# A change to a kernel

A Trainium2 kernel in raw Bass. Each change is traced through the code before it is run; then its result is given, and at the end why.

## The inputs

From the reference program:

~~~python
D_MODEL = 1024
BATCH = 1
SEQ = 512
DEPTH = 1
DEC_BATCH = 8
DEC_SEQ = 4
PAST_LEN = 1024
PAGE_SIZE = 128
HEAD_DIM = 64
CONV_CH = D_MODEL // 4
WINDOWS = (128, 512, 2048)
DILATIONS = (1, 4, 16)
N_DIL_GROUPS = len(WINDOWS)
HEADS_PER_GROUP = (D_MODEL - CONV_CH) // (N_DIL_GROUPS * HEAD_DIM)
N_ATTN_HEADS = N_DIL_GROUPS * HEADS_PER_GROUP
ATTN_WIDTH = N_ATTN_HEADS * HEAD_DIM
N_STEPS = WINDOWS[0] // DILATIONS[0]
N_KEYS = N_STEPS + 1
BLK = 128
CONV_K = 3
N_BUCKETS = 32
MAX_DISTANCE = WINDOWS[-1]
N_EXPERTS = 64
TOP_K = 8
N_ROUTE_GROUPS = 8
TOPK_GROUPS = 4
D_EXPERT = D_MODEL // 4
ROUTED_SCALE = 2.5
MOE_CHUNK = 512
RMS_EPS = 1e-6
N_PROJ = 3 * ATTN_WIDTH + 3 * CONV_CH
kernel_name = 'hymba_dilated_swa_shortconv_moe_step'
~~~

The reference program's inputs, by name, type and shape:

~~~text
x_prompt: float32 [1, 512, 1024]
x_sample: float32 [8, 4, 1024]
c_prompt: float32 [1, 1024]
c_sample: float32 [8, 1024]
cache_k_w128: float32 [1, 8, 128, 4, 64]
cache_v_w128: float32 [1, 8, 128, 4, 64]
cache_k_w512: float32 [1, 8, 512, 4, 64]
cache_v_w512: float32 [1, 8, 512, 4, 64]
cache_k_w2048: float32 [1, 8, 1024, 4, 64]
cache_v_w2048: float32 [1, 8, 1024, 4, 64]
state_conv: float32 [1, 8, 2, 256]
rel_bias: float32 [32, 12]
norm1_g: float32 [1, 1024]
norm2_g: float32 [1, 1024]
w_ada: float32 [1, 1024, 6144]
b_ada: float32 [1, 6144]
w_in: float32 [1, 1024, 3072]
q_norm_g: float32 [1, 64]
k_norm_g: float32 [1, 64]
conv_w: float32 [1, 3, 256]
w_o: float32 [1, 1024, 1024]
w_router: float32 [1, 1024, 64]
b_router: float32 [1, 64]
w_gate_e: float32 [1, 64, 1024, 256]
w_up_e: float32 [1, 64, 1024, 256]
w_down_e: float32 [1, 64, 256, 1024]
w_gate_s: float32 [1, 1024, 256]
w_up_s: float32 [1, 1024, 256]
w_down_s: float32 [1, 256, 1024]
~~~

## The kernel

This version passes the check below. Parts that the changes do not touch are left out, as marked.

~~~python
from contextlib import ExitStack
import numpy as np
import concourse.bass as bass
from concourse import mybir
F32 = mybir.dt.float32
BF16 = mybir.dt.bfloat16
I32 = mybir.dt.int32
ALU = mybir.AluOpType
ACT = mybir.ActivationFunctionType
AX = mybir.AxisListType.X
P = 128
D = 1024
KD = D // P
SEQ = 512
DIL = 4
PT_ = SEQ // DIL
B = 8
T = 4
NS = B * T
NTOK = SEQ + NS
TILES = 5
SAMPLE = 4
ORDER = [4, 0, 1, 2, 3]
TAIL = [0, 1, 2, 3, 4]
G = 3
H = 4
DH = 64
GW = H * DH
AW = G * GW
CC = 256
TOP = 8
NE = 64
FE = 256
NPROJ = 3 * AW + 3 * CC
WB = (128, 512, 1024)
DILS = (1, 4, 16)
STEPS = 128
NEG = -1.0e30
EPS = 1e-6
SEC = 6 * D
ADA_W = 2048
ADA_R = SEC // ADA_W
ADA_C = ADA_W // 512
PJ_W = 384
WO_W = (384, 384, 256)
RING = 3
KB = 3
VB = 7
SLOT = KD * PJ_W
NVEC = 9
VL = 2 * P
KEYS = (128, 128, 64)
SEG = tuple(k + NS for k in KEYS)
SOFF = (0, SEG[0], SEG[0] + SEG[1])
SW = sum(SEG)
HROW = D + 2 * NE
ET = 3
ROLES = 16
QUART = NE // ROLES
CAPS = (160, 128, 128) + (96,) * 5 + (64,) * 8
UNIT = 64
EXTRA = 6
NU = ROLES * EXTRA
ITERS = QUART + EXTRA
FAR = 1024.0
PLACES = (((1, 0, 128, 0),),
# ... lines 67 to 76 left out
NT = len(PLACES)
def blocks(t):
    step = 128 if len(PLACES[t]) == 1 else 64 if PLACES[t][1][1] == 64 else 32
    return [(c, lo + o, lo + o + step) for c, lo, hi, _ in PLACES[t] for o in range(0, hi - lo, step)]
SERVED = []
for _t in range(NT):
    SERVED += sorted({c for c, _, _, _ in PLACES[_t]} - set(SERVED))
BEGUN = [min(t for t in range(NT) if any(p[0] == c for p in PLACES[t])) for c in SERVED]
ENDED = [max(t for t in range(NT) if any(p[0] == c for p in PLACES[t])) for c in SERVED]
WB_N = 4
GROUPS = ((0, 1, 2), (3, 4, 5), (6, 7, 8), (9, 10))
SLOT_STEP = {1: (2, 0), 4: (3, 0), 6: (0, 1), 9: (1, 1)}
XB_N = 4
YB_N = 3
def filled(t, n):
    return t // n, len(range(t % n, NT, n))
def bucket(dist):
    if dist < 16:
        return dist
    large = 16 + int(np.float32(np.log(np.float32(dist) / np.float32(16))) / np.float32(np.log(2048 / 16))
                     * np.float32(16))
    return min(large, 31)
CST = {}
# ... lines 100 to 105 left out
CSTW = _off
def constants():
    c = np.zeros((P, CSTW), np.float32)
    def put(name, a):
        o, w = CST[name]
        c[:, o:o + w] = a
# ... lines 112 to 182 left out
KSEG = (((0, 0, 256), (1, 256, 384)), ((1, 0, 128), (2, 128, 384)))
def row_writes():
    out, total, sample_q = [], [0, 0, 0], 0
    for z in range(20):
        sample = ORDER[z % 5] == SAMPLE
        if z < 10:
            sample_q += 16 * sample
            out.append(("q", sample_q) if sample else (None, 0))
        else:
            total[z % 3] += 16 if sample else 32
            out.append((z % 3, total[z % 3]))
    return out, total
KN_OUT, KOUT = row_writes()
WIDE = [(g, b) for g in (1, 2) for b in range(B)]
VUNITS = [WIDE[0]]
# ... lines 198 to 200 left out
SPV = []
for _g, _b in VUNITS:
    SPV.append((SPV[-1] if SPV else 0) + (T if _g else 1))
COPY_ROWS = (32, 128, 256)
COPY_UNITS = (1, 2, 3, 4, 5, 6, 7, 30, 32, 34)
COPY_STEPS = range(4, 18, 2)
CONV = 2
HALF = SEQ // 2
CONV_PARTS = 4
def pj_done(z):
    return z + 1 + 3 * min(z // 5 + 1, 6)
def wo_done(u):
    return u + 1 + 3 * (u // 5 + 1)
# ... lines 214 to 228 left out
def build(nc, a, out):
# ... lines 230 to 233 left out
    mods_d = nc.dram_tensor("mods_d", [1 + B, SEC], F32, kind="Internal").ap()
    new_d = nc.dram_tensor("new_d", [3, NS, AW], F32, kind="Internal").ap()
    bias_d = nc.dram_tensor("bias_d", [G * H, NVEC * VL], F32, kind="Internal").ap()
    h2_d = nc.dram_tensor("h2_d", [NTOK, HROW], F32, kind="Internal").ap()
    own_d = nc.dram_tensor("own_d", [NTOK * TOP, D], F32, kind="Internal").ap()
    none_d = nc.dram_tensor("none_d", [YB_N, D], F32, kind="Internal").ap()
# ... lines 240 to 248 left out
    with ExitStack() as ctx:
        mem = ctx.enter_context(nc.sbuf_tensor("mem", [P, 53100], F32))
        top = [0]
        def take(n):
            top[0] += n
            assert top[0] <= 53100, top[0]
            return top[0] - n
        def at(off, *dims, parts=P):
            n = int(np.prod(dims))
            v = mem[0:parts, off:off + n]
            if len(dims) == 2:
                v = v.rearrange("p (a b) -> p a b", a=dims[0])
            elif len(dims) == 3:
                v = v.rearrange("p (a b c) -> p a b c", a=dims[0], b=dims[1])
            return v
        def tensor(*dims, parts=P):
            return at(take(int(np.prod(dims))), *dims, parts=parts)
        def sem(name):
            return ctx.enter_context(nc.semaphore(name))
# ... lines 268 to 275 left out
        m_cv = take(3204)
        ring = [at(m_ring + SLOT * i, SLOT) for i in range(RING)]
        ring += [at(m, ADA_W) for m in (m_mod, m_mod + ADA_W, m_qk + NVEC * VL, m_qk + NVEC * VL + ADA_W, m_cv,
                                        m_vr + 512, m_att)]
        x_t = tensor(TILES, D)
        hT = at(m_hT, KD, NTOK)
        catT = at(m_hT, KD, NTOK)
        qT, kT = at(m_qk, 6, NTOK), at(m_qk + 6 * NTOK, 6, NTOK)
        h2T = at(m_qk, KD, NTOK)
        hs = at(m_qk + KD * NTOK, 2, NTOK)
        v_r = at(m_vr, TILES, AW)
        kn = [at(m_kn + PJ_W * i, PJ_W) for i in range(3)]
# ... lines 288 to 316 left out
        def const(name, parts=P, w=None):
            o, width = CST[name]
            return cst[0:parts, o:o + (w or width)]
# ... lines 320 to 344 left out
        h2_row = [at(m_att + D * i, D) for i in range(2)]
        sg = at(m_cv, 2, NTOK)
        wd = at(m_hT, 2, D)
        shared_t = [at(m_vr + 512 * i, 512) for i in range(2)]
        RW = TILES * NE
# ... lines 350 to 373 left out
        yo = [at(m_cv + D * i, D) for i in range(YB_N)]
        sge, hh = at(m_vr, FE), at(m_vr + FE, FE)
        he = at(m_kn + HROW, 2, P)
        oneh = at(m_smp + 6 * D, TILES * ET * P // 2).bitcast(BF16).rearrange("p (k n) -> p k n", k=TILES)
        m_gu, m_dn = (m_hT, m_smp, m_ring, m_ring + 4 * D), (m_smp + 4 * D, m_mod, m_mod + 2 * D, m_qk)
        wgu = [at(m, 2, KD, FE) for m in m_gu]
        wdn = [at(m, 2, D) for m in m_dn]
        back = [at(m, D) for m in [m_ring + D * i for i in range(8)] + [m_hT + 2 * D + D * i for i in range(6)] + [
            m_qk + 5440, m_vr + D] + [m_kn + D * i for i in range(18)]]
        stack = at(m_vr + 2 * D, NS)
        def row_of(j, e):
            if TAIL[j] != SAMPLE:
                return back[TOP * j + e]
            return back[TOP * j + e // 4][NS * (e % 4):NS * (e % 4 + 1), :]
# ... lines 388 to 392 left out
        pb = [ctx.enter_context(nc.psum_tensor(f"pb{i}", [P, 512], F32)) for i in range(8)]
        s_cst, s_tables, s_in, s_x = sem("s_cst"), sem("s_tables"), sem("s_in"), sem("s_x")
        s_ring = [sem(f"s_ring{i}") for i in range(len(ring))]
        s_set, s_csig, s_cs = sem("s_set"), sem("s_csig"), sem("s_cs")
        s_cT = sem("s_cT")
# ... lines 398 to 423 left out
        s_h2w = [sem(f"s_h2w{i}") for i in range(2)]
        s_lg, s_rz, s_sc, s_su, s_sg, s_hs, s_ysh, s_M, s_G, s_gw, s_rT, s_meta = (
            sem(n) for n in ("s_lg", "s_rz", "s_sc", "s_su", "s_sg", "s_hs", "s_ysh", "s_M", "s_G", "s_gw",
                             "s_rT", "s_meta"))
        s_route, s_pick = sem("s_route"), sem("s_pick")
        s_take = sem("s_take")
        s_g2, s_j = sem("s_g2"), sem("s_j")
        s_oneh, s_im, s_ix, s_tp, s_xa, s_xd, s_gc, s_gu, s_si, s_hm, s_th, s_ht, s_dn, s_ya, s_yd, s_pair, s_sum = (
            sem(n) for n in ("s_oneh", "s_im", "s_ix", "s_tp", "s_xa", "s_xd", "s_gc", "s_gu", "s_si",
                             "s_hm", "s_th", "s_ht", "s_dn", "s_ya", "s_yd", "s_pair", "s_sum"))
        s_yo = [sem(f"s_yo{i}") for i in range(YB_N)]
        s_ga = [sem(f"s_ga{i}") for i in range(XB_N)]
        s_wgu, s_wdn = ([sem(f"s_w{q}{i}") for i in range(WB_N)] for q in ("gu", "dn"))
        s_lrow, s_fin, s_yout = sem("s_lrow"), sem("s_fin"), sem("s_yout")
        s_yf = s_ring[0:2 * TILES]
        block = ctx.enter_context(nc.Block())
        items, slots_of = ring_items()
        def previous_in_slot(n):
            same = [m for m in range(n) if slots_of[m] == slots_of[n]]
            return same[-1] if same else None
        landed = []
        for n, (kind, i) in enumerate(items):
            before = previous_in_slot(n)
            landed.append((0 if before is None else landed[before]) + 16)
        copies = []
        for caches, dsts in ((k_cache, k_sample), (v_cache, v_sample)):
            for g in range(G):
                per = (B, 2, 1)[g]
                for b in range(0, B, per):
                    dst = dsts[g][0, b:b + per].rearrange("b w h d -> b (w h d)")[:, 0:(WB[g] - T) * GW]
                    src = caches[g][0, b:b + per].rearrange("b w h d -> b (w h d)")[:, T * GW:]
                    copies.append((dst.rearrange("b (x n) -> x b n", x=COPY_ROWS[g]),
                                   src.rearrange("b (x n) -> x b n", x=COPY_ROWS[g])))
        def ring_uses(kind, i):
            return items.index((kind, i))
        def ada_after(c):
            return (1, 3) if c < 6 else (0, 1)
        def tok(j):
            return slice(P * j, P * j + (NS if j == SAMPLE else P))
        def nt(j):
            return NS if j == SAMPLE else P
        def chunked(row):
            return row.rearrange("p (k q) -> p k q", k=KD)
        def strided(row):
            return row.rearrange("p (q k) -> p k q", k=KD)
        def sc_row(n):
            return n // B, n % B
        def shared_samples(f, q):
            return pb[6][:, 64 * q:64 * q + NS] if f else pb[2 + q][:, 0:NS]
        def evac_count(z):
            return (s_pjq, z + 1) if z < 20 else (s_pjv, z - 19) if z < 34 else (s_cmul, z - 33)
        @block.sync
        def _(eng):
            eng.dma_start(crow[0:1, :], a["c_prompt"]).then_inc(s_in, 16)
            eng.dma_start(crow[1:1 + B, :], a["c_sample"]).then_inc(s_in, 16)
            eng.dma_start(rows19[0:16, :], a["state_conv"].rearrange("z b j c -> (z b j) c")).then_inc(s_in, 16)
            eng.dma_start(rows19[16:19, :], a["conv_w"].rearrange("z j c -> (z j) c")).then_inc(s_in, 16)
            eng.dma_start(rows8[:], a["norm1_g"].rearrange("z (k p) -> (z k) p", p=P)).then_inc(s_in, 16)
            eng.dma_start(b_rows[:], b_ada).then_inc(s_in, 16)
            eng.dma_start(cst[:], a["k_cst"]).then_inc(s_cst, 16)
            for r in range(DIL):
                eng.dma_start(x_t[:, r, :], xp[r]).then_inc(s_x, 16)
            eng.dma_start(x_t[0:NS, SAMPLE, :], xs).then_inc(s_x, 16)
            for n, (kind, i) in enumerate(items):
                if previous_in_slot(n) is not None:
                    k0, i0 = items[previous_in_slot(n)]
                    if k0 == "ada":
                        eng.wait_ge(s_ada, i0 + 1)
                    elif k0 == "proj":
                        eng.wait_ge(s_pj, pj_done(5 * i0 + 4 if i0 < 6 else 32 + 3 * (i0 - 6)))
                    else:
                        eng.wait_ge(s_wo, wo_done(5 * i0 + 4))
                slot = ring[slots_of[n]]
                if kind == "ada":
                    if slots_of[n] == 9:
                        eng.wait_ge(s_cT, 1)
                    dst, src = slot[:, 0:ADA_W], w_ada[:, i % KD, ADA_W * (i // KD):ADA_W * (i // KD + 1)]
                elif kind == "proj":
                    dst = slot.rearrange("p (k n) -> p k n", k=KD)
                    src = w_in[:, :, PJ_W * i:PJ_W * (i + 1)]
                elif kind == "wo":
                    dst = slot[:, 0:KD * WO_W[i]].rearrange("p (k n) -> p k n", k=KD)
                    src = w_o[:, :, sum(WO_W[:i]):sum(WO_W[:i + 1])]
                else:
                    dst = slot[:, 0:KD * FE].rearrange("p (k n) -> p k n", k=KD)
                    src = a["w_gate_s" if kind == "sgate" else "w_up_s"].rearrange("z (p k) n -> p (z k) n", p=P)
                eng.dma_start(dst, src).then_inc(s_ring[slots_of[n]], 16)
            for j, tt in enumerate(ORDER):
                eng.wait_ge(s_h2, j + 1)
                eng.dma_start(h2_d[tok(tt), 0:D], h2_row[j % 2][0:nt(tt), :]).then_inc(s_h2w[j % 2], 16)
            eng.wait_ge(s_G, 1)
            eng.wait_ge(s_j, 10)
            eng.dma_start(h2_d[0:SEQ, D:HROW].rearrange("(k p) n -> p k n", p=P), r_gd[:, 0:SAMPLE, :]).then_inc(s_gw, 16)
            eng.dma_start(h2_d[SEQ:NTOK, D:HROW], r_gd[0:NS, SAMPLE, :]).then_inc(s_gw, 16)
            def expert(q, i):
                c = SERVED[q]
                at_ = bass.ds(ITERS * c + i, 1) if not isinstance(i, int) else slice(ITERS * c + i, ITERS * c + i + 1)
                return eng.value_load(meta[0:1, at_], min_val=0, max_val=NE - 1)
            def gate_up_free(q, i):
                eng.wait_ge(s_gu, NT * i + ENDED[q - WB_N] + 1 - (NT if q < WB_N else 0))
            def down_free(q, i):
                eng.wait_ge(s_dn, 2 * NT * i + 2 * ENDED[q - WB_N] + 2 - (2 * NT if q < WB_N else 0))
            def load_gu(q, e):
                for p, name in ((0, "w_gate_e"), (1, "w_up_e")):
                    eng.dma_start(wgu[q % WB_N][:, p], a[name][0, bass.ds(e, 1)].rearrange("e (p k) f -> p (e k) f", p=P)
                                  ).then_inc(s_wgu[q % WB_N], 16)
            def load_dn(q, e):
                eng.dma_start(wdn[q % WB_N], a["w_down_e"][0, bass.ds(e, 1)].rearrange("e (p k) n -> p (e k) n", p=P)
                              ).then_inc(s_wdn[q % WB_N], 16)
# ... lines 533 to 540 left out
            load_dn(2, e2)
            eng.wait_ge(s_su, 4)
            load_gu(2, e2)
            load_gu(3, e3)
# ... lines 545 to 582 left out
        def _(eng):
# ... lines 584 to 594 left out
            def mods_out(r):
                for c in range(ADA_C):
                    c0 = ADA_W * r + 512 * c
                    eng.dma_start(mods_d[:, c0:c0 + 512], msb[32 * c:32 * c + 1 + B, :]).then_inc(s_modw, 16)
            def bcast(dst, sec, sample):
                src = mods_d[1:1 + B, D * sec:D * (sec + 1)] if sample else mods_d[0:1, D * sec:D * (sec + 1)]
                if sample:
                    for t in range(T):
                        yield dst[t:NS:T, :], src
                else:
                    yield dst, src.to_broadcast([P, D])
# ... lines 606 to 615 left out
            def bias_table(h):
                for g, v0, nv in ((0, 0, 7), (1, 7, 1), (2, 8, 1)):
                    src = bass.AP(tensor=bias_d.tensor, offset=((g * H + h) * NVEC + v0) * VL,
                                  ap=[[1, P], [VL, nv], [1, P]])
                    eng.dma_start(tb[h % 2][:, v0:v0 + nv, :], src).then_inc(s_tb[h % 2], 16)
# ... lines 621 to 638 left out
            def values(n):
                g, b = VUNITS[n]
                if n >= VB:
                    eng.wait_ge(s_spv, SPV[n - VB])
                w = KEYS[g]
                rows = v_cache[g][0, b].rearrange("(l r) h d -> l (r h d)", r=DILS[g])
                eng.dma_start(v_buf[n % VB][0:w, 0:(GW if g == 0 else D)], rows[0:w, 0:(GW if g == 0 else D)]
                              ).then_inc(s_vb[n % VB], 16)
# ... lines 647 to 689 left out
            def gather(t):
                eng.indirect_dma_start(out=xg[t % XB_N][:], out_offset=None, in_=h2_d,
                                       in_offset=bass.IndirectOffsetOnAxis(ap=ix[:, t:t + 1], axis=0),
                                       bounds_check=NTOK - 1, oob_is_err=False).then_inc(s_ga[t % XB_N], 16)
            def scatter(t):
                eng.indirect_dma_start(out=own_d, out_offset=bass.IndirectOffsetOnAxis(ap=iy[:, t:t + 1], axis=0),
                                       in_=yo[t % YB_N][:], in_offset=None,
                                       bounds_check=NTOK * TOP - 1, oob_is_err=False).then_inc(s_yo[t % YB_N], 16)
# ... lines 698 to 700 left out
            for t in range(3):
                gather(t)
            eng.wait_ge(s_su, 4)
            eng.wait_ge(s_hs, 2)
            eng.memset(xg[3][:], 0.0).then_inc(s_set, 1)
# ... lines 706 to 735 left out
        def _(eng):
# ... lines 737 to 792 left out
            for c in range(8):
                for j, tt in enumerate(ORDER if c < 6 else range(3)):
# ... lines 795 to 814 left out
                    elif z < 34:
                        eng.wait_ge(s_pj, pj_done(z))
                        dst = (uT, gT)[(z - 30) // 2][:, z % 2, :]
                        eng.activation(dst[:, 0:HALF], pb[z % 2][:, 0:HALF], ACT.Copy)
                        eng.activation(dst[:, HALF:NTOK], pb[2 + z % 2][:, 0:NTOK - HALF], ACT.Copy).then_inc(s_pjv, 1)
                    if 1 <= z <= 20:
                        if z == 1:
# ... lines 822 to 875 left out
                    eng.activation(pT_t[i][:, 0:512], pb[4][:, :], ACT.Copy).then_inc(s_T, 1)
                    eng.wait_ge(s_Tp, 2 * u)
                    eng.activation(pT_t[i][:, 512:768], pb[5][:, 0:256], ACT.Copy).then_inc(s_T, 1)
            eng.wait_ge(s_fold, len(WIDE))
            for hh in range(2):
                o = pb[7][DH * hh:DH * (hh + 1), 0:384].rearrange("p (q s n) -> p s q n", q=6, s=2)[:, hh]
                eng.activation(catT[DH * hh:DH * (hh + 1), 0:6, SEQ:NTOK], o, ACT.Copy).then_inc(s_sO, 1)
            for i in range(3):
                eng.wait_ge(s_kout[i], KOUT[i])
            eng.wait_ge(s_vout, 16 * (DIL * G + 1))
            for kv, dsts in ((1, k_sample), (2, v_sample)):
                for g in range(G):
                    eng.dma_start(dsts[g][0, :, WB[g] - T:, :, :].rearrange("b t h d -> b t (h d)"),
                                  new_d[kv].rearrange("(b t) n -> b t n", t=T)[:, :, GW * g:GW * (g + 1)]
                                  ).then_inc(s_newrows, 16)
            for copy in copies[copied + len(COPY_STEPS):]:
                eng.dma_start(*copy).then_inc(s_caches, 16)
            for j, tt in enumerate(ORDER):
                eng.wait_ge(s_x1, 10 + j + 1)
                if j:
                    eng.wait_ge(s_ss2, j)
                eng.activation(junk[0:nt(tt), :], x_t[0:nt(tt), tt, :], ACT.Square,
                               accum_out=ss2[0:nt(tt), tt:tt + 1]).then_inc(s_ss2, 1)
                eng.wait_ge(s_var2, j + 1)
                eng.activation(rs2[0:nt(tt), tt:tt + 1], ss2[0:nt(tt), tt:tt + 1], ACT.Sqrt).then_inc(s_sd2, 1)
            eng.wait_ge(s_rz, 1)
            def sigmoid(j):
                tt = ORDER[j]
                eng.wait_ge(s_lg, j + 1)
                eng.activation(r_sc[0:nt(tt), NE * tt:NE * (tt + 1)], pb[4 + j % 2][0:nt(tt), 0:NE], ACT.Sigmoid
                               ).then_inc(s_sc, 1)
            for j, tt in enumerate(ORDER):
                n = nt(tt)
                for half in range(2):
                    eng.wait_ge(s_h2p, 2 * j + half + 1)
                    eng.activation(h2T[:, 4 * half:4 * half + 4, tok(tt)],
                                   pb[2 + half][:, 0:4 * n].rearrange("p (k n) -> p k n", k=4),
                                   ACT.Copy).then_inc(s_h2T, 1)
                if j:
                    sigmoid(j - 1)
            sigmoid(TILES - 1)
            for f in range(2):
                if f:
                    eng.wait_ge(s_route, 2)
                    eng.activation(rT[:, 0:512], pb[4][0:NE, :], ACT.Copy)
                    eng.activation(rT[:, 512:TILES * P], pb[5][0:NE, 0:P], ACT.Copy).then_inc(s_rT, 1)
                eng.wait_ge(s_su, 2 * f + 1)
                eng.activation(sg[:, f, 0:SEQ], pb[4 * f][:, :], ACT.Silu)
                eng.activation(sg[:, f, SEQ:NTOK], shared_samples(f, 0), ACT.Silu).then_inc(s_sg, 1)
            def x_evac(m):
                eng.wait_ge(s_tp, 2 * m + 1)
                eng.activation(xT[:, 0:4, :], pb[4][:, :].rearrange("p (k n) -> p k n", k=4), ACT.Copy).then_inc(s_xa, 1)
            x_evac(0)
            eng.nop().then_inc(s_ya, 1)
            eng.wait_ge(s_meta, 2)
            groups = eng.value_load(meta[0:1, ROLES * ITERS:ROLES * ITERS + 1], min_val=QUART, max_val=ITERS - 1)
            with eng.Fori(0, groups) as i:
                def gate(t):
                    eng.wait_ge(s_gu, NT * i + t + 1)
                    eng.activation(sge, pb[t % 2][:, 0:FE], ACT.Silu).then_inc(s_si, 1)
                def h_evac(t):
                    eng.wait_ge(s_th, NT * i + t + 1)
                    eng.activation(he, pb[6][:, 0:2 * P].rearrange("p (f n) -> p f n", f=2), ACT.Copy).then_inc(s_ht, 1)
                def y_evac(t):
                    eng.wait_ge(s_dn, 2 * NT * i + 2 * t + 1)
                    eng.wait_ge(s_yo[t % YB_N], 16 * filled(t, YB_N)[1] * i + 16 * filled(t, YB_N)[0] + 16)
                    eng.activation(yo[t % YB_N][:, 0:512], pb[2][:, :], ACT.Copy).then_inc(s_ya, 1)
                for t in range(NT):
                    if t:
                        h_evac(t - 1)
                    gate(t)
                    x_evac(NT * i + t + 1)
                    if t:
                        y_evac(t - 1)
                h_evac(NT - 1)
                y_evac(NT - 1)
            for j, tt in enumerate(TAIL):
                eng.wait_ge(s_fin, j + 1)
                eng.dma_start(ys if tt == SAMPLE else yp[tt], x_t[0:nt(tt), tt, :]).then_inc(s_yout, 16)
            eng.wait_ge(s_yout, 16 * TILES)
        @block.tensor
        def _(eng):
            ident, flip = const("ident"), const("flip")
            def turn(dst, src, parts):
                return eng.transpose(dst, src, ident[0:parts, 0:parts])
            def ring_in(n):
                eng.wait_ge(s_ring[slots_of[n]], landed[n])
            eng.wait_ge(s_cst, 16)
            eng.wait_ge(s_cs, 1)
            for k in range(KD):
                last = turn(pb[6][:, 9 * k:9 * k + 9], csig[:, P * k:P * (k + 1)], 9)
            last.then_inc(s_cT, 1)
            turn(pb[6][:, 192:211], rows19[:, 0:P], 19)
            turn(pb[6][:, 211:230], rows19[:, P:CC], 19)
            turn(pb[6][:, 230:230 + KD], rows8[:, :], KD).then_inc(s_cT, 1)
            def ada(i):
# ... lines 972 to 980 left out
                for c in range(ADA_C):
                    mm = eng.matmul(bank[32 * c:32 * c + 32, :], lhsT=cT[:, k, :], rhs=ring[slots_of[n]][:, 512 * c:512 * c + 512],
                                    start=False, stop=(k == KD - 1))
                mm.then_inc(s_ada, 1)
# ... lines 985 to 1006 left out
            def first_turn(j):
                tt = ORDER[j]
                n = nt(tt)
                eng.wait_ge(s_h, j + 1)
                for k in range(KD):
                    if k % 4 == 0 and j:
                        eng.wait_ge(s_hT, 2 * j - 1 + k // 4)
                    mm = turn(pb[2 + k // 4][:, n * (k % 4):n * (k % 4 + 1)], xn[j % 2][0:n, P * k:P * (k + 1)], n)
                    if k % 4 == 3:
                        mm.then_inc(s_hTp, 1)
# ... lines 1017 to 1024 left out
            def quarters(bank, width, xT, w, done):
                for k in range(KD):
                    c0 = NS * (k % 4)
                    mm = eng.matmul(bank[c0:c0 + NS, 0:width], lhsT=xT[:, k, tok(SAMPLE)], rhs=w[:, k, :],
                                    start=(k < 4), stop=(k >= KD - 4))
                    if k >= KD - 4:
                        mm.then_inc(done, 1)
# ... lines 1032 to 1044 left out
            for c in range(8):
                n = ring_uses("proj", c)
                ring_in(n)
                w = ring[slots_of[n]].rearrange("p (k n) -> p k n", k=KD)
                for j, tt in enumerate(ORDER if c < 6 else range(3)):
                    z = 5 * c + j if c < 6 else 30 + 3 * (c - 6) + j
# ... lines 1051 to 1062 left out
                    else:
                        for k in range(KD):
                            eng.matmul(pb[z % 2][:, 0:HALF], lhsT=w[:, k, P * j:P * (j + 1)], rhs=hT[:, k, 0:HALF],
                                       start=(k == 0), stop=(k == KD - 1))
                            mm = eng.matmul(pb[2 + z % 2][:, 0:NTOK - HALF], lhsT=w[:, k, P * j:P * (j + 1)],
                                            rhs=hT[:, k, HALF:NTOK], start=(k == 0), stop=(k == KD - 1))
                    if c >= 6 or tt != SAMPLE:
                        mm.then_inc(s_pj, 1)
# ... lines 1071 to 1095 left out
            def wide_values(m):
                g, b = WIDE[m]
                n = VUNITS.index(WIDE[m])
                eng.wait_ge(s_vb[n % VB], 16 * (n // VB + 1))
                if m >= 2:
                    eng.wait_ge(s_mask, m - 1)
                for t in range(T):
                    pr = spT[0:KEYS[g], g, :].rearrange("p (x t) -> p t x", t=T)[:, t]
                    eng.matmul(pb[2 * (m % 2) + 1][NS * t:NS * (t + 1), GW:2 * GW], lhsT=pr,
                               rhs=v_buf[n % VB][0:KEYS[g], GW * t:GW * (t + 1)], start=True, stop=True
                               ).then_inc(s_spv, 1)
            def fold_values(m):
                g, b = WIDE[m]
                eng.wait_ge(s_mask, m + 1)
                for hp in range(2):
                    q = 2 * g + hp
                    o = pb[7][:, 64 * q:64 * (q + 1)].rearrange("p (s n) -> p s n", s=2)
                    mm = eng.matmul(o[:, :, T * b:T * (b + 1)], lhsT=vmul[m % 2][:, P * hp:P * (hp + 1)],
                                    rhs=fold[:, b], start=False, stop=(m == len(WIDE) - 1), skip_group_check=True)
                mm.then_inc(s_fold, 1)
# ... lines 1116 to 1191 left out
            for o in range(3):
                n = ring_uses("wo", o)
                ring_in(n)
                w = ring[slots_of[n]][:, 0:KD * WO_W[o]].rearrange("p (k n) -> p k n", k=KD)
                for j, tt in enumerate(ORDER):
                    u = 5 * o + j
# ... lines 1198 to 1207 left out
            def router(j):
                tt = ORDER[j]
                eng.wait_ge(s_h2T, 2 * j + 2)
                if j >= 2:
                    eng.wait_ge(s_sc, j - 1)
                for k in range(KD):
                    mm = eng.matmul(pb[4 + j % 2][0:nt(tt), 0:NE], lhsT=h2T[:, k, tok(tt)], rhs=wr[:, k, :],
                                    start=(k == 0), stop=(k == KD - 1))
                mm.then_inc(s_lg, 1)
            for j, tt in enumerate(ORDER):
                n = nt(tt)
                eng.wait_ge(s_h2, j + 1)
                for k in range(KD):
                    if k % 4 == 0 and j:
                        eng.wait_ge(s_h2T, 2 * j - 1 + k // 4)
                    mm = turn(pb[2 + k // 4][:, n * (k % 4):n * (k % 4 + 1)], h2_row[j % 2][0:n, P * k:P * (k + 1)], n)
                    if k % 4 == 3:
                        mm.then_inc(s_h2p, 1)
                if j:
                    router(j - 1)
            router(TILES - 1)
            n_g, n_u = (ring_uses(k, 0) for k in ("sgate", "sup"))
            eng.wait_ge(s_wg, 15)
            eng.wait_ge(s_h2T, 2 * TILES)
            ring_in(n_g)
            ring_in(n_u)
            upper, ones = const("upper"), const("ones")
            def ranks():
                eng.wait_ge(s_sc, TILES)
                eng.wait_ge(s_M, 2)
                for j in range(TILES):
                    eng.matmul(pb[7][0:NE, 0:NE], lhsT=onesb[:, 0:NE], rhs=r_mb[:, NE * j:NE * (j + 1)],
                               start=(j == 0), stop=(j == TILES - 1))
                for j in range(TILES):
                    mm = eng.matmul(pb[7][0:NE, NE:NE + 1], lhsT=r_mb[:, NE * j:NE * (j + 1)], rhs=onesb[:, 0:1],
                                    start=(j == 0), stop=(j == TILES - 1))
                mm.then_inc(s_route, 1)
                for k in range(TILES):
                    to = pb[4 + k // 4][0:NE, P * (k % 4):P * (k % 4 + 1)]
                    for j in range(k + 1):
                        mm = eng.matmul(to, lhsT=r_mb[:, NE * j:NE * (j + 1)], rhs=upperb if j == k else onesb,
                                        start=(j == 0), stop=(j == k))
                mm.then_inc(s_route, 1)
            def served(lo, hi):
                at_ = NE if lo == 0 else 0
                eng.matmul(pb[7][at_:at_ + 1, P:P + hi - lo], lhsT=const("iotacol", parts=NE), rhs=e_pick[:, lo:hi],
                           start=True, stop=True).then_inc(s_route, 1)
            def places():
                eng.wait_ge(s_rT, 1)
                w = ROLES * ITERS
                for k in range(TILES):
                    to = pb[2][:, w * k:w * (k + 1)] if k < 3 else pb[6][:, P + w * (k - 3):P + w * (k - 2)]
                    eng.matmul(to, lhsT=rT[:, P * k:P * (k + 1)], rhs=e_pick, start=True, stop=False)
                    mm = eng.matmul(to, lhsT=ones[0:NE, :], rhs=e_from, start=False, stop=True)
                mm.then_inc(s_route, 1)
            def shared_prompt(f, q, ks):
                w = ring[slots_of[(n_g, n_u)[q]]][:, 0:KD * FE].rearrange("p (k n) -> p k n", k=KD)
                for k in ks:
                    eng.matmul(pb[4 * f + q][:, :], lhsT=w[:, k, P * f:P * (f + 1)], rhs=h2T[:, k, 0:SEQ],
                               start=(k == 0), stop=(k == KD - 1))
            def shared_rest(f, q):
                w = ring[slots_of[(n_g, n_u)[q]]][:, 0:KD * FE].rearrange("p (k n) -> p k n", k=KD)
                for k in range(KD):
                    mm = eng.matmul(shared_samples(f, q), lhsT=w[:, k, P * f:P * (f + 1)],
                                    rhs=h2T[:, k, SEQ:NTOK], start=(k == 0), stop=(k == KD - 1))
                mm.then_inc(s_su, 1)
            def units():
                eng.matmul(pb[2][0:NE, 0:1], lhsT=upper[0:NE, 0:NE], rhs=e_units, start=True, stop=True)
                eng.matmul(pb[2][0:1, 1:2], lhsT=ones[0:NE, 0:1], rhs=e_units, start=True, stop=True
                           ).then_inc(s_route, 1)
            def slots(n, g):
                eng.wait_ge(s_oneh, n + 1)
                if not isinstance(n, int) or n:
                    eng.wait_ge(s_ix, n)
                for t in range(len(GROUPS[g])):
                    for k in range(TILES):
                        mm = eng.matmul(pb[7][:, 2 * P + 3 * t:2 * P + 3 * t + 3], lhsT=oneh[:, k, P * t:P * (t + 1)],
                                        rhs=slotb[:, 3 * k:3 * k + 3], start=(k == 0), stop=(k == TILES - 1))
                mm.then_inc(s_im, 1)
            shared_prompt(0, 0, range(KD))
            shared_rest(0, 0)
            ranks()
            shared_prompt(0, 1, range(0, 3))
            eng.wait_ge(s_pick, 1)
            served(0, NE)
            eng.wait_ge(s_sg, 1)
            eng.wait_ge(s_pick, 2)
            units()
            shared_prompt(0, 1, range(3, 7))
            eng.wait_ge(s_pick, 3)
            served(NE, ROLES * ITERS)
            places()
            shared_prompt(0, 1, range(7, KD))
            shared_rest(0, 1)
            shared_prompt(1, 0, range(0, 3))
            slots(0, 0)
            shared_prompt(1, 0, range(3, KD))
            shared_rest(1, 0)
            shared_prompt(1, 1, range(KD))
            slots(1, 1)
            eng.wait_ge(s_sg, 2)
            shared_rest(1, 1)
            eng.wait_ge(s_hs, 2)
            def x_turn(b, landed_):
                eng.wait_ge(s_ga[b], landed_)
                for k in range(KD):
                    mm = turn(pb[4 + k // 4][:, P * (k % 4):P * (k % 4 + 1)], xg[b][:, P * k:P * (k + 1)], P)
                    if k % 4 == 3:
                        mm.then_inc(s_tp, 1)
            x_turn(0, 16)
            eng.wait_ge(s_meta, 2)
            groups = eng.value_load(meta[0:1, ROLES * ITERS:ROLES * ITERS + 1], min_val=QUART, max_val=ITERS - 1)
            with eng.Fori(0, groups) as i:
                def weights(t, sems, each):
                    for q in range(ROLES):
                        if BEGUN[q] == t:
                            eng.wait_ge(sems[q % WB_N], each * (ROLES // WB_N) * i + each * (q // WB_N + 1))
                def gate_up(t, ks):
                    for k in ks:
                        for c, lo, hi in blocks(t):
                            mm = eng.matmul(pb[t % 2][lo:hi, :].rearrange("p (q f) -> p q f", q=2), lhsT=xT[:, k, lo:hi],
                                            rhs=wgu[SERVED.index(c) % WB_N][:, :, k, :], start=(k == 0), stop=(k == KD - 1))
                    if k == KD - 1:
                        mm.then_inc(s_gu, 1)
                def h_turn(t):
                    eng.wait_ge(s_hm, NT * i + t + 1)
                    for f in range(2):
                        mm = turn(pb[6][:, P * f:P * (f + 1)], hh[:, P * f:P * (f + 1)], P)
                    mm.then_inc(s_th, 1)
                def down(t):
                    weights(t, s_wdn, 16)
                    eng.wait_ge(s_ht, NT * i + t + 1)
                    for half in range(2):
                        eng.wait_ge((s_ya, s_yd)[half], NT * i + t + 1)
                        for f in range(2):
                            for c, lo, hi in blocks(t):
                                mm = eng.matmul(pb[2 + half][lo:hi, :], lhsT=he[:, f, lo:hi],
                                                rhs=wdn[SERVED.index(c) % WB_N][:, f, 512 * half:512 * half + 512],
                                                start=(f == 0), stop=(f == 1))
                        mm.then_inc(s_dn, 1)
                for t in range(NT):
                    weights(t, s_wgu, 32)
                    eng.wait_ge(s_xa, NT * i + t + 1)
                    eng.wait_ge(s_xd, NT * i + t + 1)
                    gate_up(t, range(0, 4))
                    if t:
                        h_turn(t - 1)
                    gate_up(t, range(4, KD))
                    n = (t + 1) % NT
# ... lines 1357 to 1359 left out
                    if t in SLOT_STEP:
                        g, later = SLOT_STEP[t]
                        slots(4 * (i + later) + g, g)
                h_turn(NT - 1)
                down(NT - 1)
            def shared_down(u):
                tt, half = TAIL[u // 2], u % 2
                if u >= 8:
                    eng.wait_ge(s_ysh, u - 7)
                for f in range(2):
                    eng.matmul(pb[u % 8][0:nt(tt), :], lhsT=hs[:, f, tok(tt)], rhs=wd[:, f, 512 * half:512 * half + 512],
                               start=(f == 0), stop=False)
            def expert_sum(j):
# ... lines 1373 to 1398 left out
        def _(eng):
            links = [0]
            def link(ins):
                links[0] += 1
                ins.then_inc(s_link, 1)
                eng.wait_ge(s_link, links[0])
# ... lines 1405 to 1426 left out
            rows_of = pb[5][:, :].rearrange("p (j c r) -> p j c r", j=4, c=ADA_C)
            for a_ in range(2):
                ks = slice(4 * a_, 4 * a_ + 4)
                eng.tensor_copy(shT[:, ks, :], rows_of[:, :, a_, 0:1 + B])
                last = eng.scalar_tensor_tensor(out=scT[:, ks, :], in0=rows_of[:, :, 2 + a_, 0:1 + B], scalar=1.0,
                                                in1=g1col[:, ks].unsqueeze(2).to_broadcast([P, 4, 1 + B]), op0=ALU.add,
                                                op1=ALU.mult)
            last.then_inc(s_m1, 1)
# ... lines 1435 to 1437 left out
            def by_sample(v):
                return v[:, :, 1:1 + B].unsqueeze(3).to_broadcast([P, KD, B, T])
# ... lines 1440 to 1458 left out
            def add_parts(bank, width):
                link(eng.tensor_copy(part[:, 0:width], bank[0:NS, 0:width]))
                for c0 in (NS, 2 * NS, 3 * NS):
                    last = eng.tensor_tensor(part[:, 0:width], bank[c0:c0 + NS, 0:width], part[:, 0:width], ALU.add)
                    if c0 < 3 * NS:
                        link(last)
                return last
            scored = 0
            for c in range(8):
                for j, tt in enumerate(ORDER if c < 6 else range(3)):
# ... lines 1469 to 1500 left out
                    elif z >= 34:
# ... lines 1502 to 1506 left out
                        for r0, bank in ((0, pb[z % 2]), (DIL // 2, pb[2 + z % 2])):
                            eng.tensor_tensor(nat[:, r0:r0 + DIL // 2],
                                              bank[:, 0:HALF].rearrange("p (r l) -> p r l", r=DIL // 2),
                                              ur[:, r0:r0 + DIL // 2], ALU.mult)
                        eng.tensor_tensor(upS[:, m, :, 2:2 + T],
                                          pb[2 + z % 2][:, HALF:NTOK - HALF].rearrange("p (b t) -> p b t", t=T),
                                          uT[:, m, SEQ:NTOK].rearrange("p (b t) -> p b t", t=T), ALU.mult
                                          ).then_inc(s_cmul, 1)
# ... lines 1515 to 1558 left out
            def norm(u):
                i = u % 2
                eng.wait_ge(s_ex, u + 1)
                link(eng.reciprocal(rz[:, i:i + 1], zs[:, i:i + 1]))
                eng.tensor_scalar(sc_t[i][:], sc_t[i][:], rz[:, i:i + 1], None, ALU.mult).then_inc(s_P, 1)
            def mask(m):
                if m >= 2:
                    eng.wait_ge(s_fold, m - 1)
                eng.tensor_tensor(vmul[m % 2], pb[2 * (m % 2) + 1][:, GW:2 * GW], headmask, ALU.mult).then_inc(s_mask, 1)
# ... lines 1568 to 1594 left out
            def inverse_rms(j):
                tt = ORDER[j]
                n = nt(tt)
                eng.wait_ge(s_ss2, j + 1)
                eng.tensor_scalar(ss2[0:n, tt:tt + 1], ss2[0:n, tt:tt + 1], 1.0 / D, EPS, ALU.mult, ALU.add
                                  ).then_inc(s_var2, 1)
                eng.wait_ge(s_sd2, j + 1)
                link(eng.reciprocal(rs2[0:n, tt:tt + 1], rs2[0:n, tt:tt + 1]))
                if j == 0:
                    eng.wait_ge(s_m2, 16 * 2 * (T + 1))
            def second_norm(j):
                tt = ORDER[j]
                n, s = nt(tt), int(tt == SAMPLE)
                if j >= 2:
                    eng.wait_ge(s_h2p, 2 * j - 2)
                    eng.wait_ge(s_h2w[j % 2], 16 * (j // 2))
                row = chunked(h2_row[j % 2][0:n, :])
                link(eng.scalar_tensor_tensor(out=row, in0=strided(x_t[0:n, tt, :]), scalar=rs2[0:n, tt:tt + 1],
                                              in1=strided(m2[s][1][0:n, :]), op0=ALU.mult, op1=ALU.mult))
                eng.tensor_tensor(row, row, strided(m2[s][2][0:n, :]), ALU.add).then_inc(s_h2, 1)
# ... lines 1615 to 1643 left out
            def r3(v):
                return v.rearrange("p (k n) -> p k n", k=TILES)
# ... lines 1646 to 1654 left out
            def r4(v):
                return v.rearrange("p (k g h) -> p k g h", k=TILES, g=8)
# ... lines 1657 to 1726 left out
                def by_role(v):
                    return v.rearrange("p k (c n) -> p k c n", c=ROLES)
                eng.tensor_copy(table[:, k0:k0 + nk, :, 0:QUART], by_role(got[:, :, 0:NE]))
                link(eng.tensor_scalar(late, got[:, :, NE:], UNIT - FAR, 4.0 * FAR, ALU.is_ge, ALU.mult))
                link(eng.tensor_tensor(table[:, k0:k0 + nk, :, QUART:ITERS], by_role(got[:, :, NE:]), by_role(late), ALU.add))
            def one_hot(g, i, n):
                if not isinstance(n, int) or n:
                    eng.wait_ge(s_im, n)
                for j, t in enumerate(GROUPS[g]):
                    for c, lo, hi, p0 in PLACES[t]:
                        at_ = bass.ds(ITERS * c + i, 1) if not isinstance(i, int) else slice(ITERS * c + i, ITERS * c + i + 1)
                        last = eng.tensor_tensor(oneh[:, :, P * j + lo:P * j + hi], pos[:, :, at_].to_broadcast([P, TILES, hi - lo]),
                                                 const("place")[:, p0:p0 + hi - lo].unsqueeze(1).to_broadcast([P, TILES, hi - lo]),
                                                 ALU.is_equal)
                last.then_inc(s_oneh, 1)
            def link_rows(ins, count):
                ins.then_inc(s_lrow, 1)
                eng.wait_ge(s_lrow, count)
            def rows(g, n):
                eng.wait_ge(s_im, n + 1)
                w, t0 = len(GROUPS[g]), GROUPS[g][0]
                got = pb[7][:, 2 * P:2 * P + 3 * w].rearrange("p (t n) -> p t n", n=3)
                none = im_none[:, t0:t0 + w]
                link_rows(eng.tensor_scalar(none, got[:, :, 2], const("negdummy"), const("dummy"), ALU.mult, ALU.add),
                          2 * n + 1)
                link_rows(eng.tensor_tensor(im_part[:, 0:w], none, got[:, :, 0], ALU.add), 2 * n + 2)
                eng.tensor_tensor(ix[:, t0:t0 + w], im_part[:, 0:w], got[:, :, 1], ALU.add).then_inc(s_ix, 1)
            def x_evac(m):
                eng.wait_ge(s_tp, 2 * m + 2)
                eng.tensor_copy(xT[:, 4:8, :], pb[5][:, :].rearrange("p (k n) -> p k n", k=4)).then_inc(s_xd, 1)
            taken_ = eng.alloc_register("taken_")
            eng.reg_mov(taken_, 0)
            def taken(t, i):
                eng.wait_ge(s_ga[t % XB_N], 16 * filled(t, XB_N)[1] * i + 16 * filled(t, XB_N)[0] + 16)
                eng.reg_add(taken_, taken_, 1)
                cols = xg[t % XB_N][:, D:HROW].rearrange("p (s e) -> p e s", s=2)
                for c, lo, hi, _ in PLACES[t]:
                    at_ = bass.ds(ITERS * c + i, 1) if not isinstance(i, int) else slice(ITERS * c + i, ITERS * c + i + 1)
                    e = eng.value_load(meta[0:1, at_], min_val=0, max_val=NE - 1)
                    last = eng.tensor_copy(gd[t][lo:hi, :].unsqueeze(1), cols[lo:hi, bass.ds(e, 1), :])
                last.then_inc(s_take, 1)
                eng.wait_ge(s_take, taken_)
                eng.scalar_tensor_tensor(out=iy[:, t:t + 1], in0=im_none[:, t:t + 1], scalar=float(4 * TOP),
                                         in1=gd[t][:, 1:2], op0=ALU.mult, op1=ALU.add).then_inc(s_gc, 1)
            def shared_mul(f):
                eng.wait_ge(s_su, 2 * f + 2)
                eng.wait_ge(s_sg, f + 1)
                eng.tensor_tensor(hs[:, f, 0:SEQ], pb[4 * f + 1][:, :], sg[:, f, 0:SEQ], ALU.mult)
                eng.tensor_tensor(hs[:, f, SEQ:NTOK], shared_samples(f, 1), sg[:, f, SEQ:NTOK], ALU.mult
                                  ).then_inc(s_hs, 1)
            eng.wait_ge(s_meta, 2)
            one_hot(0, 0, 0)
            rows(0, 0)
            one_hot(1, 0, 1)
            shared_mul(0)
            rows(1, 1)
            shared_mul(1)
            taken(0, 0)
            x_evac(0)
            eng.nop().then_inc(s_yd, 1)
            groups = eng.value_load(meta[0:1, ROLES * ITERS:ROLES * ITERS + 1], min_val=QUART, max_val=ITERS - 1)
            with eng.Fori(0, groups) as i:
                def gated(t):
                    eng.wait_ge(s_gu, NT * i + t + 1)
                    eng.wait_ge(s_si, NT * i + t + 1)
                    def pairs(v):
                        return v.rearrange("p (f k) -> p f k", k=2)
                    eng.scalar_tensor_tensor(out=hh.rearrange("p (k f) -> p f k", k=2), in0=pairs(pb[t % 2][:, FE:2 * FE]),
                                             scalar=gd[t][:, 0:1], in1=pairs(sge), op0=ALU.mult, op1=ALU.mult
                                             ).then_inc(s_hm, 1)
                def y_evac(t):
                    eng.wait_ge(s_dn, 2 * NT * i + 2 * t + 2)
                    eng.wait_ge(s_yo[t % YB_N], 16 * filled(t, YB_N)[1] * i + 16 * filled(t, YB_N)[0] + 16)
                    eng.tensor_copy(yo[t % YB_N][:, 512:D], pb[3][:, :]).then_inc(s_yd, 1)
                for t in range(NT):
                    n = (t + 1) % NT
                    if t in SLOT_STEP:
                        g, later = SLOT_STEP[t]
                        one_hot(g, i + later if later else i, 4 * (i + later) + g)
                    taken(n, i if n else i + 1)
                    gated(t)
                    x_evac(NT * i + t + 1)
                    if t:
                        y_evac(t - 1)
                    if t in SLOT_STEP:
                        rows(g, 4 * (i + later) + g)
                y_evac(NT - 1)
            link(eng.tensor_reduce(stack, const("ident").rearrange("p (q m) -> p m q", q=P // NS), AX, ALU.add))
            eng.wait_ge(s_g2, 16 * (T + 1))
            def pairs_of(j):
                for e in range(0, TOP, 4):
                    h = 2 * j + e // 4
                    eng.wait_ge(s_yf[h], 16 * (slots_of.count(h) + 4))
                    if TAIL[j] != SAMPLE:
                        for into, other in ((e, e + 1), (e + 2, e + 3)):
                            eng.tensor_tensor(row_of(j, into), row_of(j, into), row_of(j, other), ALU.add).then_inc(s_pair, 1)
                if TAIL[j] == SAMPLE:
                    eng.tensor_tensor(back[TOP * j], back[TOP * j], back[TOP * j + 1], ALU.add).then_inc(s_pair, 1)
# ... lines 1825 to 1843 left out
_OUTS = ([(1, SEQ, D), (B, T, D)] + [(1, 1, min(w, SEQ), H, DH) for w in (128, 128, 512, 512, 2048, 2048)]
         + [(1, 1, 2, CC)] + [(1, B, min(w, 1024), H, DH) for w in (128, 128, 512, 512, 2048, 2048)]
         + [(1, B, 2, CC)])
def kernel(**inputs):
# ... lines 1848 to 1854 left out
    for n, x in arrays.items():
        feeds[f"in_{n}"] = x
        aps[n] = nc.dram_tensor(f"in_{n}", x.shape, mybir.dt.from_np(x.dtype), kind="ExternalInput").ap()
    outs = [nc.dram_tensor(f"out_{i}", s, F32, kind="ExternalOutput").ap() for i, s in enumerate(_OUTS)]
# ... lines 1859 to 1862 left out
~~~

## The check

Each version is built for the chip and then run in the instruction-level simulator with its race detector on. The run must end, and the outputs must be finite and agree with the reference within bounds. A version can fail by a data race, a semaphore race, a deadlock, NaN or inf, wrong values, a read of memory that it has not written, or a refusal by the build. The simulator fills memory that was never written with NaN and refuses most reads of bytes that still belong to an earlier tile. The race detector takes semaphore waits and drains, with what follows from them, as order. Queue order serves between TensorE's matmuls and transposes, except in the row-tile case below; on another engine it does not order a compute instruction's write after an earlier compute instruction's read, whatever the distance. It also counts as data races, when nothing orders them, two engines on one PSUM bank and 32-partition quadrant, reads included; two matmuls from different row tiles of one tiling mode into one bank and quadrant; and two Pool instructions in which different Q7 cores both read or both write the same 16 partitions, the cores being counted from each operand's start partition. A wait on an engine's compute instruction covers its earlier compute instructions. Most reads of SBUF or PSUM bytes last written under another tensor's name are refused, padding included.

## Change 1, to the kernel above

~~~diff
--- before.py
+++ after.py
@@ -468,8 +468,9 @@
             return row.rearrange("p (q k) -> p k q", k=KD)
         def sc_row(n):
             return n // B, n % B
-        def shared_samples(f, q):
-            return pb[6][:, 64 * q:64 * q + NS] if f else pb[2 + q][:, 0:NS]
+        def shared_halves(f, q):
+            later = pb[(1, 3, 5, 1)[2 * f + q]]
+            return pb[4 * f][:, HALF * q:HALF * (q + 1)], later[:, 0:NTOK - HALF]
         def evac_count(z):
             return (s_pjq, z + 1) if z < 20 else (s_pjv, z - 19) if z < 34 else (s_cmul, z - 33)
         @block.sync
@@ -920,8 +921,9 @@
                     eng.activation(rT[:, 0:512], pb[4][0:NE, :], ACT.Copy)
                     eng.activation(rT[:, 512:TILES * P], pb[5][0:NE, 0:P], ACT.Copy).then_inc(s_rT, 1)
                 eng.wait_ge(s_su, 2 * f + 1)
-                eng.activation(sg[:, f, 0:SEQ], pb[4 * f][:, :], ACT.Silu)
-                eng.activation(sg[:, f, SEQ:NTOK], shared_samples(f, 0), ACT.Silu).then_inc(s_sg, 1)
+                early, later = shared_halves(f, 0)
+                eng.activation(sg[:, f, 0:HALF], early, ACT.Silu)
+                eng.activation(sg[:, f, HALF:NTOK], later, ACT.Silu).then_inc(s_sg, 1)
             def x_evac(m):
                 eng.wait_ge(s_tp, 2 * m + 1)
                 eng.activation(xT[:, 0:4, :], pb[4][:, :].rearrange("p (k n) -> p k n", k=4), ACT.Copy).then_inc(s_xa, 1)
@@ -1260,17 +1262,16 @@
                     eng.matmul(to, lhsT=rT[:, P * k:P * (k + 1)], rhs=e_pick, start=True, stop=False)
                     mm = eng.matmul(to, lhsT=ones[0:NE, :], rhs=e_from, start=False, stop=True)
                 mm.then_inc(s_route, 1)
-            def shared_prompt(f, q, ks):
+            def shared_product(f, q, ks):
                 w = ring[slots_of[(n_g, n_u)[q]]][:, 0:KD * FE].rearrange("p (k n) -> p k n", k=KD)
+                early, later = shared_halves(f, q)
                 for k in ks:
-                    eng.matmul(pb[4 * f + q][:, :], lhsT=w[:, k, P * f:P * (f + 1)], rhs=h2T[:, k, 0:SEQ],
+                    eng.matmul(early, lhsT=w[:, k, P * f:P * (f + 1)], rhs=h2T[:, k, 0:HALF],
                                start=(k == 0), stop=(k == KD - 1))
-            def shared_rest(f, q):
-                w = ring[slots_of[(n_g, n_u)[q]]][:, 0:KD * FE].rearrange("p (k n) -> p k n", k=KD)
-                for k in range(KD):
-                    mm = eng.matmul(shared_samples(f, q), lhsT=w[:, k, P * f:P * (f + 1)],
-                                    rhs=h2T[:, k, SEQ:NTOK], start=(k == 0), stop=(k == KD - 1))
-                mm.then_inc(s_su, 1)
+                    mm = eng.matmul(later, lhsT=w[:, k, P * f:P * (f + 1)], rhs=h2T[:, k, HALF:NTOK],
+                                    start=(k == 0), stop=(k == KD - 1))
+                if ks[-1] == KD - 1:
+                    mm.then_inc(s_su, 1)
             def units():
                 eng.matmul(pb[2][0:NE, 0:1], lhsT=upper[0:NE, 0:NE], rhs=e_units, start=True, stop=True)
                 eng.matmul(pb[2][0:1, 1:2], lhsT=ones[0:NE, 0:1], rhs=e_units, start=True, stop=True
@@ -1284,29 +1285,25 @@
                         mm = eng.matmul(pb[7][:, 2 * P + 3 * t:2 * P + 3 * t + 3], lhsT=oneh[:, k, P * t:P * (t + 1)],
                                         rhs=slotb[:, 3 * k:3 * k + 3], start=(k == 0), stop=(k == TILES - 1))
                 mm.then_inc(s_im, 1)
-            shared_prompt(0, 0, range(KD))
-            shared_rest(0, 0)
+            shared_product(0, 0, range(KD))
             ranks()
-            shared_prompt(0, 1, range(0, 3))
+            shared_product(0, 1, range(0, 3))
             eng.wait_ge(s_pick, 1)
             served(0, NE)
             eng.wait_ge(s_sg, 1)
             eng.wait_ge(s_pick, 2)
             units()
-            shared_prompt(0, 1, range(3, 7))
+            shared_product(0, 1, range(3, 7))
             eng.wait_ge(s_pick, 3)
             served(NE, ROLES * ITERS)
             places()
-            shared_prompt(0, 1, range(7, KD))
-            shared_rest(0, 1)
-            shared_prompt(1, 0, range(0, 3))
+            shared_product(0, 1, range(7, KD))
+            shared_product(1, 0, range(0, 3))
             slots(0, 0)
-            shared_prompt(1, 0, range(3, KD))
-            shared_rest(1, 0)
-            shared_prompt(1, 1, range(KD))
+            shared_product(1, 0, range(3, KD))
+            shared_product(1, 1, range(KD))
             slots(1, 1)
             eng.wait_ge(s_sg, 2)
-            shared_rest(1, 1)
             eng.wait_ge(s_hs, 2)
             def x_turn(b, landed_):
                 eng.wait_ge(s_ga[b], landed_)
@@ -1771,8 +1768,9 @@
             def shared_mul(f):
                 eng.wait_ge(s_su, 2 * f + 2)
                 eng.wait_ge(s_sg, f + 1)
-                eng.tensor_tensor(hs[:, f, 0:SEQ], pb[4 * f + 1][:, :], sg[:, f, 0:SEQ], ALU.mult)
-                eng.tensor_tensor(hs[:, f, SEQ:NTOK], shared_samples(f, 1), sg[:, f, SEQ:NTOK], ALU.mult
+                early, later = shared_halves(f, 1)
+                eng.tensor_tensor(hs[:, f, 0:HALF], early, sg[:, f, 0:HALF], ALU.mult)
+                eng.tensor_tensor(hs[:, f, HALF:NTOK], later, sg[:, f, HALF:NTOK], ALU.mult
                                   ).then_inc(s_hs, 1)
             eng.wait_ge(s_meta, 2)
             one_hot(0, 0, 0)
~~~

### Trace

1. Hunks in order.
- `shared_samples` goes. `shared_halves(f, q)` returns `pb[4 * f][:, HALF * q:HALF * (q + 1)]` and `pb[(1, 3, 5, 1)[2 * f + q]][:, 0:NTOK - HALF]`.
- ScalarE: the two Silu instructions per f read the q=0 halves (256 and 288 columns) and write `sg`; `s_sg` is unchanged.
- TensorE: `shared_prompt` and `shared_rest` become `shared_product`, two matmuls per k, with `s_su` raised when `ks[-1] == KD - 1`.
- TensorE sequence: the `shared_rest` calls go, including the one after `eng.wait_ge(s_sg, 2)`. All other waits stay.
- VectorE: `shared_mul` reads the q=1 halves and writes `hs`.

2. Places and shapes. HALF = 256 and NTOK = 544, so the later half is 288 wide.
- (0,0): pb0 columns 0:256 and pb1 0:288.
- (0,1): pb0 columns 256:512 and pb3 0:288.
- (1,0): pb4 columns 0:256 and pb5 0:288.
- (1,1): pb4 columns 256:512 and pb1 0:288.
Each output stays within one 2 KiB bank (512 fp32). Moving operands are `h2T[:, k, 0:256]` and `h2T[:, k, 256:544]`, which cover all tokens. `sg` and `hs` are likewise written over 0:256 and 256:544, so no column is left unwritten. Shapes agree.

3. Is `s_su` still counted correctly?
- (0,0) with range(8) ends at k=7: value 1.
- (0,1) comes as 0..2, 3..6 and 7. Only the last piece has `ks[-1] == 7`: value 2.
- (1,0) comes as 0..2 and 3..7: value 3.
- (1,1): value 4.
The consumers want `2 * f + 1` (1, 3), `2 * f + 2` (2, 4) and 4. The increment sits on the last matmul of the later half, and matmuls complete in program order, so it covers the early half too. The counts close.

4. Do the accumulation groups damage one another? Bank pb0 holds two groups, (0,0) in columns 0:256 and (0,1) in 256:512. The `start` of (0,1) at k=0 clears written-bits for the whole bank, but (0,0) has finished all eight k by then, and the Trainium skill (PSUM page) says only bits are cleared, not data. The pieces of (0,1) are separated by `served` (pb7), `units` (pb2) and `places` (pb2, pb6); none starts a group in pb0 or pb3. The pieces of (1,0) are separated by `slots(0, 0)` in pb7. In pb4 the two groups are also sequential. The sums are undisturbed.

5. Are the banks free of earlier readers when taken over?
- pb3: its last printed use is the h2 transposes, read by ScalarE into `h2T`; TensorE has `eng.wait_ge(s_h2T, 2 * TILES)` before the shared products. Closed.
- pb4 and pb5 for (1,0): `ranks()` wrote them and ScalarE copies them into `rT`; `places()` has `eng.wait_ge(s_rT, 1)` before `shared_product(1, 0, range(0, 3))`. Closed.
- pb1 for (1,1): ScalarE read it as the later half of (0,0); `eng.wait_ge(s_sg, 1)` stands before `units()`. Closed.

6. The shared bank pb0: can ScalarE read columns 0:256 while TensorE writes 256:512? ScalarE at f=0 waits `s_su` >= 1 and issues `eng.activation(sg[:, f, 0:HALF], early, ACT.Silu)` on pb0. TensorE, after raising `s_su` to 1, runs `ranks()`, then `shared_product(0, 1, range(0, 3))`, which writes pb0. Its `eng.wait_ge(s_sg, 1)` comes only after those three k and `served(0, NE)`. In between stand `s_sc` >= TILES and `s_M` >= 2. The sigmoids precede the Silu on ScalarE, so `s_sc` does not cover it. The lines that raise `s_M` are left out, so an order through it cannot be excluded from print alone. Before the change that work went to pb1, while ScalarE read pb0 and pb2; the `s_sg` wait stood ahead of `units()`, which writes pb2.

7. The same question for pb4 needs no hidden line. TensorE issues:
`shared_product(1, 0, range(3, KD))`
`shared_product(1, 1, range(KD))`
back to back. The last matmul of the first call raises `s_su` to 3. The second call contains no wait; its k=0 matmul writes pb4 columns 256:512 over all 128 partitions. ScalarE at f=1 waits `s_su` >= 3, then reads pb4 columns 0:256 over all 128 partitions and raises `s_sg` to 2 only after the second Silu. TensorE's `eng.wait_ge(s_sg, 2)` stands after the whole of (1,1) and `slots(1, 1)`. Thus the read and eight writes to pb4 are ordered by nothing. The read cannot be earlier than `s_su` = 3, and no wait on TensorE after that increment precedes the writes.

8. Do disjoint columns excuse it? The Trainium skill's PSUM page says that two engines on one bank and 32-partition quadrant at once raise `PSUM_COLLISION`, disjoint columns included, with reads mostly returning wrong data. The check counts this as a data race. Both accesses touch all four quadrants, so it applies.

9. The remaining pairs, briefly.
- VectorE `shared_mul(0)` reads pb0 256:512 and pb3 after `s_su` >= 2 and `s_sg` >= 1; ScalarE has then finished pb0, and TensorE writes neither bank again until `eng.wait_ge(s_hs, 2)` has passed.
- `shared_mul(1)` waits `s_su` >= 4 and `s_sg` >= 2 before pb4 and pb1, so ScalarE and VectorE do not meet there.
- `s_su` = 4 no longer implies `s_sg` = 2. Of its printed users, the loads into gate-up slots 2 and 3 overwrite ring bytes, whose matmuls are complete by then, not `sg`; the Pool branch also waits `s_hs` >= 2.
- Deadlock: `s_sg` = 2 needs `s_su` = 3 and `s_route` = 2, both raised by TensorE before it waits. No cycle.

10. Weighing. Values, counts, shapes and bank takeover hold. Packing both products' early halves into one bank lets TensorE write the second product while ScalarE drains the first. The pb4 case is unordered by the printed lines on every schedule; the pb0 case comes earlier and is unordered unless a left-out line closes it. Either is a PSUM bank conflict, so the forecast is a data race.

Verdict before the run: it fails with a data race (chance of passing: 3 in 100).

### Result

The version failed with a data race.

~~~text
PsumBankConflict: PSUM bank conflict (core 0): PE WRITE(pb0) and the earlier Activation READ(pb0) both use PSUM bank 0, partitions 0-31, and nothing orders them: the earlier instruction is Activation instruction #277 and engine PE is only synchronized with Activation instructions through #276.
Prior Instruction I-1899 : ACT Activation wait:S[s_su]>=1 out=[dt.float32@mem_set+40192:[[53100, 128], [1, 256]]] in=[dt.float32@pb0_set:[[512, 128], [1, 256]], 0, 1, 0] func=ActivationFunctionType.Silu 
Current Instruction I-3683 :  PE Matmult out=[dt.float32@pb0_set+256:[[512, 128], [1, 256]]] in=[dt.float32@mem_set+13568:[[53100, 128], [1, 256]], dt.float32@mem_set+3072:[[53100, 128], [1, 128]]] start_tensor_calc=True stop_tensor_calc=False tile_size=(128, 128) tile_position=(0, 0) 
~~~

## Trying a fix

Step 6 found it: Activation #277 is the f=0 Silu on `pb0` 0:256; the write at `pb0`+256 starts product (0,1), with PE synchronized only through #276. Step 7's `pb4` shares the slip. A repair can keep ScalarE's and TensorE's concurrent products in different banks.

~~~diff
--- before.py
+++ after.py
@@ -470,6 +470,6 @@
             return n // B, n % B
         def shared_halves(f, q):
-            later = pb[(1, 3, 5, 1)[2 * f + q]]
-            return pb[4 * f][:, HALF * q:HALF * (q + 1)], later[:, 0:NTOK - HALF]
+            early, later = ((0, 2), (1, 3), (4, 5), (0, 6))[2 * f + q]
+            return pb[early][:, 0:HALF], pb[later][:, 0:NTOK - HALF]
         def evac_count(z):
             return (s_pjq, z + 1) if z < 20 else (s_pjv, z - 19) if z < 34 else (s_cmul, z - 33)
~~~

Concurrent products now use separate banks. `s_sg` >= 1 precedes `units()` on `pb2` and reuse of `pb0`; `s_rT` precedes `pb4` and `pb5`. Main risk: product (1,1) fills `pb6` after `slots(0, 0)`, whose `s_oneh` wait likely covers VectorE's left-out reads of `places()`. The passing kernel already wrote `pb6` at that stage. Counts and widths stay unchanged, so a pass is expected. Chance of passing: 90 in 100.

The patched version passed the check.

The run confirms that no race is left on `pb0` or elsewhere in the simulator; the patched version was not run on a chip. The patch cures the fault by placement alone: no wait is added, and TensorE may still write (0,1) while ScalarE reads (0,0). It gives up the packing of two early halves per bank, so the four products use seven banks, not five. That `s_oneh` covers the readers of `pb6` was a guess at left-out lines. The `pb4` entry was not tested alone.

## Why change 1 failed

The rule that decides the case is in the check, and the Trainium skill's PSUM page agrees: a TensorE write and a ScalarE read of one bank and quadrant at the same time collide even at disjoint columns, so a chip whose accesses overlap is harmed too (not run). Before the change the prompt products had a bank each, and `shared_rest(1, 1)`, which shared `pb6` with (1,0), stood behind `eng.wait_ge(s_sg, 2)`.

The trace in hindsight. Steps 6 to 8 decided it: step 6 found the reported `pb0` pair but left it open on the unprinted lines that raise `s_M`; the message settles that they do not order this read before the write. Step 7's `pb4` pair rests on printed lines alone; no run reached it, and the patched version, which puts (1,1) in `pb0` and `pb6`, lacks it. Step 9 holds for the failing version.

To carry over. When two matmul groups share a PSUM bank and a 32-partition quadrant, check that another engine's read of the first group is ordered before or after each matmul of the second group, since disjoint columns do not separate them.
